# A change to a kernel

A Trainium2 kernel in Tile. Each change is traced through the code before it is run; then its result is given, and at the end why.

## The inputs

From the reference program:

~~~python
D_MODEL = 1024
BATCH = 1
SEQ = 256
DEPTH = 2
CTX_LEN = 256
GRID_W = 64
EPS = 1e-6
CHUNK = 64
CONV_W = 5
S5_WIDTH = D_MODEL // 2
S5_GROUP = 16
S5_GROUPS = S5_WIDTH // S5_GROUP
S5_STATE = 64
GDN_DK = 128
GDN_DV = 128
GDN_WIDTH = D_MODEL // 2
GDN_HEADS = GDN_WIDTH // GDN_DV
GDN_CONV_CH = 2 * GDN_HEADS * GDN_DK + GDN_WIDTH
M2_WIDTH = D_MODEL
M2_HEADDIM = 64
M2_HEADS = M2_WIDTH // M2_HEADDIM
M2_GROUPS = 2
M2_HPG = M2_HEADS // M2_GROUPS
M2_STATE = 128
M2_CONV_CH = M2_WIDTH + 2 * M2_GROUPS * M2_STATE
MIX_WIDTH = S5_WIDTH + GDN_WIDTH + M2_WIDTH
IN_SIZES = (S5_WIDTH, GDN_CONV_CH, GDN_WIDTH, 2 * GDN_HEADS, 2 * GDN_HEADS,
            M2_WIDTH, M2_CONV_CH, 2 * M2_HEADS)
D_IN = sum(IN_SIZES)
D_FF = 256 * ((8 * D_MODEL // 3 + 255) // 256)
N_EXPERTS = 8
TOP_K = 2
F32 = jnp.float32
kernel_name = "hybrid_s5_gdn_ssd_moe_prefix_dit"
~~~

The reference program's inputs, by name, type and shape:

~~~text
x: float32 [1, 256, 1024]
c: float32 [1, 1024]
ctx: float32 [1, 256, 1024]
c_ctx: float32 [1024]
ada_w: float32 [2, 1024, 6144]
ada_b: float32 [2, 6144]
norm1_g: float32 [2, 1024]
norm2_g: float32 [2, 1024]
w_in: float32 [2, 1024, 5168]
w_out: float32 [2, 2048, 1024]
s5_lam_re: float32 [2, 2, 32, 64]
s5_lam_im: float32 [2, 2, 32, 64]
s5_b_re: float32 [2, 2, 32, 64, 16]
s5_b_im: float32 [2, 2, 32, 64, 16]
s5_c_re: float32 [2, 2, 32, 16, 64]
s5_c_im: float32 [2, 2, 32, 16, 64]
s5_log_dt: float32 [2, 2, 32]
s5_d: float32 [2, 512]
s5_w_glu: float32 [2, 512, 512]
gdn_conv_w: float32 [2, 5, 1536]
gdn_a_log: float32 [2, 2, 4]
gdn_dt_bias: float32 [2, 2, 4]
gdn_norm_g: float32 [2, 128]
m2_conv_w: float32 [2, 5, 1536]
m2_conv_b: float32 [2, 1536]
m2_a_log: float32 [2, 2, 16]
m2_dt_bias: float32 [2, 2, 16]
m2_d: float32 [2, 16]
m2_norm_g: float32 [2, 1024]
ffn_w_gate: float32 [1, 1024, 2816]
ffn_w_up: float32 [1, 1024, 2816]
ffn_w_down: float32 [1, 2816, 1024]
moe_router: float32 [1, 1024, 8]
moe_w_gate: float32 [1, 8, 1024, 2816]
moe_w_up: float32 [1, 8, 1024, 2816]
moe_w_down: float32 [1, 8, 2816, 1024]
final_norm_g: float32 [1024]
~~~

## The kernel

This version passes the check below. Parts that the changes do not touch are left out, as marked.

~~~python
from contextlib import ExitStack, contextmanager
from itertools import chain, cycle
import numpy as np
import concourse.bass as bass
import concourse.tile as tile
from concourse import mybir
from concourse._compat import with_exitstack
F32 = mybir.dt.float32
F32R = mybir.dt.float32r
I32 = mybir.dt.int32
AF = mybir.ActivationFunctionType
OP = mybir.AluOpType
# ... lines 13 to 16 left out
T = 512
# ... lines 18 to 23 left out
CST = ["ident", "ones", "le", "ge", "gt", "lt", "blk16"]
LEVELS = [16, 32, 64]
Q0 = dict(
    pb=1.0, sc=2.5, tl=1.5, th=0.5, nb=7.5, db=1.9, ab1=0.85, ab2=3.0, sb=3.5, u=1.02, st=0.6, qkv=1.0, g0=2.0,
    gd=1.0, gl=1.1, g1=2.0, xb=2.0, m2=4.0, yo0=1.06, yo1=1.0, yo2=1.67, yo3=5.0, parts=0, w=0.8, gdl=1.0, gdo=1.0,
    m2o=3.9, m2g=4.0, qk=1.0, qq=1.0, qv=1.0, sm=1.0, gi1=1.12, gl3=1.12, sg=3.2, qo=(1, 0, 2), gx=0, wr=3, wh=4,
    wl=4, st_=4, yr=2, iv=5, b_in=4, b_xt=3, b_xe=4, b_E=4, mm=(0, 1), px=(2, 3, 4), bg=(5, 6, 7), ad=(7,), so=(6, 5),
    m2b=(0, 1))
Q1 = dict(
    pb=1.62, sc=1.5, tl=0.9, th=0.5, nb=7.2, db=1.9, ab1=3.54, ab2=1.86, sb=4.22, u=1.0, st=1.69, qkv=1.0, g0=2.0,
    gd=1.0, gl=1.1, g1=2.0, xb=2.0, m2=3.98, yo0=5.0, yo1=1.6, yo2=5.0, yo3=4.98, parts=10, w=1.4, gdl=3.71, gdo=1.0,
    m2o=4.0, m2g=4.0, qk=1.0, qq=1.0, qv=1.0, sm=0.7, gi1=1.0, gl3=1.1, sg=3.5, qo=(1, 0, 2), gx=0, wr=3, wh=4, wl=4,
    st_=4, yr=2, iv=5, b_in=4, b_xt=3, b_xe=4, b_E=5, mm=(0, 1, 5), px=(2, 3, 4), bg=(6, 7), ad=(7,), so=(6, 5),
    m2b=(0, 1))
Q = [Q0, Q1]
# ... lines 39 to 68 left out
class Net:
    def __init__(self, ctx, tc, A, out, dump=None):
# ... lines 71 to 74 left out
        self.wpool = self.wstack.enter_context(tc.tile_pool(name="wts", bufs=2, side="right"))
        self.dram = ctx.enter_context(tc.tile_pool(name="scr", bufs=1, space=DRAM))
        self.psum = ctx.enter_context(tc.tile_pool(name="psum", bufs=1, space=PSUM))
        self.psum_split(mm=(0, 1), px=(2, 3), bg=(4, 5, 6, 7), ad=(6, 7))
# ... lines 79 to 126 left out
    def ps(self, tag="px"):
        return self.psum.tile([128, 512], F32, name=f"bank{next(self.turn[tag])}")
    def mm(self, *a, **k):
        return self.nc.tensor.matmul(*a, **k)
# ... lines 131 to 133 left out
    def ada_prep(self):
# ... lines 135 to 138 left out
        nc.scalar.activation(th, cc, AF.Tanh, scale=0.5)
# ... lines 140 to 144 left out
    def ada(self, l, g, p, bufs, cw):
        nc = self.nc
        W = self.A["ada_w"][l][:, g * 2048:(g + 1) * 2048].rearrange("k (j c) -> k j c", j=4)
        ps = self.ps("ad")
        for c0 in range(0, 512, cw):
            for k in range(KT):
                w = p.tile([128, 4, cw], F32, name="ada", tag="ada", bufs=bufs)
                nc.sync.dma_start(w, W[k * 128:(k + 1) * 128, :, c0:c0 + cw])
# ... lines 153 to 212 left out
        self.psum_split(mm=(0, 1), px=(2, 3), bg=(4, 5, 6, 7), ad=(6, 7))
        return pu
    def rsqrt(self, pool, out, v, shape, s=1.0, e=EPS, tiles=None):
# ... lines 216 to 218 left out
        nc.scalar.activation(y0, v, AF.Abs_reciprocal_sqrt, scale=s, bias=self.epst[:, 0:1] if e else 0.0)
# ... lines 220 to 224 left out
        ps = self.ps("mm")
# ... lines 226 to 254 left out
    def wload(self, src, nk, ncol, keep=None):
        nc = self.nc
        q = Q[0]
# ... lines 258 to 261 left out
            w = self.wpool.tile([128, 512], F32, name="wr", tag="wr", bufs=q["wr"])[:, :n * ncol]
            wH = p.tile([128, 512], F32R, name="wH", bufs=bh)[:, :n * ncol]
# ... lines 264 to 271 left out
    def mm3(self, ps, w, h, first, last, tiles=None):
# ... lines 273 to 281 left out
        ps = self.ps("mm")
# ... lines 283 to 306 left out
    def s5_tables(self, l, side, lo, hi, U=None, B=None, lam=None):
# ... lines 308 to 315 left out
        with tc.tile_pool(name="s5tab", bufs=1, side=side, reuse_waits="tile") as p, self.band(lo):
# ... lines 317 to 388 left out
            for q in range(4):
                bcs.append(p.tile([128, 4, 8, 16], F32, name="bc", bufs=1))
# ... lines 391 to 395 left out
            for q in range(4):
                g0 = 8 * q
                bc = bcs[q]
                def bq(t):
                    return t[:, g0:g0 + 8].unsqueeze(2).to_broadcast([128, 8, 16])
                def b2(t):
                    return t[:, g0:g0 + 8].unsqueeze(3).to_broadcast([128, 8, 2, 16])
                WV = [p.tile([128, 8, 2, 9, 16], F32, name=f"WV{x}") for x in range(2)]
                with self.band(hi):
                    for x in range(2):
                        nc.scalar.activation(WV[x][:, :, 1, 0, :], bc[:, 2 + x], AF.Copy, scale=1.0 - 2 * x)
# ... lines 407 to 410 left out
                with self.band(hi):
                    for x in range(2):
                        V = WV[x][:, :, 1]
                        VY = p.tile([128, 8, 8, 16], F32, name="VY", tag="W2", bufs=2)
# ... lines 415 to 418 left out
                    for x in range(2):
                        W = WV[x][:, :, 0]
                        nc.scalar.activation(W2[x][0:64], W[0:64, :, 7::-1, :], AF.Copy)
                        nc.scalar.activation(W2[x][64:128], W[64:128, :, 0:8, :], AF.Copy)
                        nc.scalar.activation(w0[x][0:64, :, 0, :], W[0:64, :, 0, :], AF.Copy)
                        nc.scalar.activation(w0[x][64:128, :, 1, :], W[64:128, :, 0, :], AF.Copy)
# ... lines 425 to 503 left out
    def s5_scan(self, l, p, B, lam):
        nc = self.nc
        XD = self.dram.tile([128, 4, 2, 8, 64], F32, name=f"XD{l}")
        def add(e, i0, n):
            d = 1 << e
            for k0 in range(0, n, 8):
# ... lines 510 to 514 left out
                for x in range(2):
                    t.append(p.tile([128, 8, 2, 32], F32, name="s5t", bufs=Q[l]["st_"])[:, :m])
                    nc.gpsimd.tensor_tensor(t[x], src[:, :, ::-1, :] if x else src,
                                            lam[:, e, x].unsqueeze(1).to_broadcast([128, m, 2, 32]), op=OP.mult)
# ... lines 519 to 525 left out
        for q in range(4):
            gs = slice(q * 8, q * 8 + 8)
            for x in range(2):
                X = p.tile([128, 8, 64], F32, name="s5X", tag="s5t", bufs=Q[l]["st_"])
# ... lines 530 to 534 left out
    def s5_out(self, l, uD, UD, XD, yD, t0, side):
# ... lines 536 to 540 left out
        for gh in range(2):
            ysb = p.tile([128, 8, 8, 16], F32, name="s5y", bufs=1)
            for q in (2 * gh, 2 * gh + 1):
# ... lines 544 to 552 left out
                VY = []
                for x in range(2):
                    VY.append(p.tile([128, 8, 128], F32, name="s5V", bufs=2))
# ... lines 556 to 567 left out
            for par in range(2):
                u.append(p.tile([128, T], F32, name=f"s5u{par}", tag="s5u", bufs=2))
# ... lines 570 to 581 left out
            for par in range(2):
                ge = u[par][:, t0:]
                nc.scalar.activation(ge, ge, AF.Gelu_apprx_tanh)
                nc.sync.dma_start(geD[:, par * 2 + gh, 0:n], ge)
        q_.close()
        with self.band((1 if l == 0 else 11) + Q[l]["sg"]):
            self.s5_gate(l, geD, yD, n, side)
    def s5_gate(self, l, geD, yD, n, side):
# ... lines 590 to 593 left out
        for j in range(4):
            ge = gL[:, j].bitcast(F32)
            nc.sync.dma_start(ge, geD[:, j, 0:n])
            nc.scalar.activation(gH[:, j], ge, AF.Copy)
            nc.vector.tensor_tensor(gL[:, j], ge, gH[:, j].bitcast(F32), op=OP.subtract)
        for m in range(4):
            ge = p.tile([128, n], F32, name="s5ge", bufs=2)
            nc.sync.dma_start(ge, geD[:, m, 0:n])
# ... lines 602 to 607 left out
            nc.vector.tensor_mul(yy, ge, yy)
            nc.sync.dma_start(yD[:, m, 0:n], yy)
        q_.close()
    def smalls(self, l, p, tp, h):
# ... lines 612 to 622 left out
        x, e, s, s2, y, sp = (tl(n) for n in ("sm_x", "sm_e", "sm_s", "sm_s2", "sm_y", "sp"))
        nc.vector.tensor_tensor(x, pv[:, :, 0:40], self.prm(l, "dtb").unsqueeze(1).to_broadcast(sh), op=OP.add)
        nc.scalar.activation(e, x, AF.Abs)
        nc.scalar.activation(e, e, AF.Exp, scale=-1.0)
# ... lines 627 to 634 left out
        nc.vector.scalar_tensor_tensor(sp, x, 0.0, y, op0=OP.max, op1=OP.add)
# ... lines 636 to 638 left out
        nc.vector.scalar_tensor_tensor(la, sp, -1.0, an.unsqueeze(1).to_broadcast(sh), op0=OP.mult, op1=OP.mult)
# ... lines 640 to 646 left out
        nc.scalar.activation(beta, beta, AF.Exp, scale=-1.0)
# ... lines 648 to 651 left out
        for d in range(2):
            self.mm(pc[:, d * 80:(d + 1) * 80], self.le if d == 0 else self.ge, lav[:, d], start=True, stop=True,
# ... lines 654 to 661 left out
        nc.vector.tensor_tensor(dde, ex[:, 1, :, :, 0:16],
                                sp.rearrange("p t (d h) -> p d t h", d=2)[:, :, :, 0:16], op=OP.mult)
        return dict(sp=sp, dde=dde, la=la2.bitcast(F32), beta=beta, cs=ex[:, 0], de=ex[:, 1], tot=ex[:, 2])
    def decay_quad(self, p, sm, t, h0, out, tag, bufs):
        nc = self.nc
        ps = self.ps(tag)
        for d in range(2):
            r = p.tile([128, 8, 128], F32R, name="dq_r", bufs=bufs)
            v = sm["la"][:, t, d * 5 + h0 // 4].rearrange("p x h -> p (x h)")
            nc.gpsimd.affine_select(r, v.unsqueeze(2).to_broadcast([128, 8, 128]), pattern=[[0, 8], [1 if d == 0 else -1, 128]],
# ... lines 672 to 676 left out
    def conv_silu(self, p, ps, w, b, out):
# ... lines 678 to 686 left out
        if b is None:
            nc.scalar.activation(acc, psv, AF.Copy, scale=w[:, 2:3])
        else:
            nc.scalar.activation(acc, psv, AF.Identity, bias=b, scale=w[:, 2:3])
# ... lines 691 to 708 left out
    def gdn_scales(self, p, tp, sm, kss):
# ... lines 710 to 720 left out
        for d in range(2):
            nc.vector.tensor_mul(bs[:, :, d, :], r2, sm["beta"][:, :, d * 4:(d + 1) * 4])
            nc.vector.tensor_mul(ks[:, :, d, :], bs[:, :, d, :], sm["de"][:, d, :, 16:20])
        return nrm, bs, ks
    def gdn_prep(self, p, tp, kT, qT, bs, sm, t0):
# ... lines 726 to 729 left out
        def product(f, W, name):
# ... lines 731 to 734 left out
            nc.vector.tensor_tensor(m, ps.rearrange("p (h c) -> p h c", h=4), W, op=OP.mult)
            return m
        for t in range(4):
            sl = slice(t * 128, (t + 1) * 128)
            W = tp.tile(sh, F32, name="gd_W")
            self.decay_quad(tp, sm, t, 16, W, "px", 1)
            kw.append(product(lambda h: kT[:, h, sl], W, f"gd_kw{t}"))
# ... lines 742 to 744 left out
            if t * 128 >= t0:
                so = slice(t * 128 - t0, (t + 1) * 128 - t0)
                qw[t] = product(lambda h: qT[:, h, so], W, f"gd_qw{t}")
# ... lines 748 to 752 left out
        def bc(m):
            return m.unsqueeze(1).to_broadcast(s16)
        U, X = [], []
        for d in range(2):
            u = tp.tile(s16, F32, name=f"gd_u{d}")
            x = p.tile(s16, F32, name=f"gd_x{d}")
            nc.vector.tensor_tensor(u.rearrange("p (t h) c -> p t h c", t=4), c16.rearrange("p (t h) c -> p t h c", t=4),
                                    bs[:, :, d, :].unsqueeze(3).to_broadcast([128, 4, 4, 16]), op=OP.mult)
            nc.vector.tensor_tensor(u, u, bc(self.up16 if d == 0 else self.lo16), op=OP.mult)
            nc.vector.tensor_copy(x, bc(self.id16))
            U.append(u)
            X.append(x)
        for k in range(15):
            for d in range(2):
# ... lines 767 to 772 left out
                nc.gpsimd.tensor_tensor(prod, row, U[d][:, :, kk:kk + 1].to_broadcast([128, 16, n]), op=OP.mult)
                nc.vector.tensor_tensor(X[d][:, :, cs], X[d][:, :, cs], prod, op=OP.subtract)
        return kw, qw, X
    def gdn(self, l, p, kT, qT, vD, kD, prep, nrm, bs, ks, qss, sm, szD, yD, t0, b0):
# ... lines 777 to 782 left out
        def col(m):
            return m.unsqueeze(2).to_broadcast(sh)
# ... lines 785 to 790 left out
        nc.gpsimd.tensor_scalar(ncs, sm["cs"][:, :, :, 16:20], -1.0, None, op0=OP.mult)
        S, vp, ktk, os = {}, {}, {}, {}
        def inverses(gr):
            X = {}
            for t, d in gr:
                X[t, d] = p.tile(sh, F32, name="iv_X", bufs=Q[l]["iv"])
                nc.gpsimd.tensor_tensor(X[t, d].rearrange("p h (b c) -> p h b c", c=16),
                                        x16[d][:, 4 * t:4 * t + 4].unsqueeze(2).to_broadcast([128, 4, 8, 16]),
                                        self.blk16.rearrange("p (b c) -> p b c", c=16).unsqueeze(1).to_broadcast([128, 4, 8, 16]),
                                        op=OP.mult)
            for b in LEVELS:
                Z, W = {}, {}
                for t, d in gr:
# ... lines 804 to 807 left out
                    for h in range(4):
                        nc.scalar.activation(Z[t, d][:, h], pz[:, h * 128:(h + 1) * 128], AF.Copy, scale=bs[:, t, d, h:h + 1])
                for t, d in gr:
                    pq = mm4(lambda h: kw[t][:, h], lambda h: Z[t, d][:, h])
                    W[t, d] = p.tile(sh, F32, name="iv_Q", tag="iv_Q", bufs=2)
                    nc.vector.tensor_tensor(W[t, d], v4(pq), self.mt[b, d].unsqueeze(1).to_broadcast(sh), op=OP.mult)
                for t, d in gr:
                    px = mm4(lambda h: W[t, d][:, h], lambda h: X[t, d][:, h])
# ... lines 816 to 823 left out
        def step(t, d, Y, last):
            sl = slice(t * 128, (t + 1) * 128)
            so = slice(t * 128 - t0, (t + 1) * 128 - t0)
            cs = sm["cs"][:, d, t, 16:20]
# ... lines 828 to 836 left out
            if old is not None and t >= first:
                pqs = mm4(lambda h: qT[:, h, so], lambda h: old[:, h])
                qs = p.tile(sh, F32, name="gd_qs", bufs=1)
                for h in range(4):
                    nc.scalar.activation(qs[:, h], pqs[:, h * 128:(h + 1) * 128], AF.Copy, scale=cs[:, h:h + 1])
            pw = mm4(lambda h: Y[:, h], lambda h: r[:, h])
            if not last:
                vk = p.tile(sh, F32, name="gd_vk", tag="iv_Q", bufs=2)
                nc.vector.tensor_tensor(vk, v4(pw), col(ks[:, t, d, :]), op=OP.mult)
                pu = mm4(lambda h: ktk[t][:, h], lambda h: vk[:, h])
                if old is not None:
                    nc.gpsimd.tensor_tensor(old, old, col(sm["tot"][:, d, t, 16:20]), op=OP.mult)
                    nc.vector.tensor_tensor(old, v4(pu), old, op=OP.add)
                else:
                    S[d] = p.tile(sh, F32, name=f"gd_S{d}", bufs=1)
                    nc.scalar.activation(S[d], v4(pu), AF.Copy)
            if t < first:
                return
            vb = p.tile(sh, F32, name="gd_vb", bufs=1)
            nc.vector.tensor_tensor(vb, v4(pw), col(bs[:, t, d, :]), op=OP.mult)
            at = p.tile(sh, F32, name="gd_A", bufs=1)
            nc.gpsimd.affine_select(at, qw[t], pattern=[[0, 4], [1 if d == 0 else -1, 128]], compare_op=OP.is_ge, fill=0.0,
                                    base=0, channel_multiplier=-1 if d == 0 else 1)
            po = mm4(lambda h: at[:, h], lambda h: vb[:, h])
            if t not in os:
                ot = os[t] = p.tile(sh, F32, name="gd_o", bufs=2)
                if old is not None:
                    nc.vector.tensor_tensor(ot, v4(po), qs, op=OP.add)
                else:
                    nc.scalar.activation(ot, v4(po), AF.Copy)
            else:
                ot = os[t]
                nc.vector.tensor_tensor(ot, v4(po), ot, op=OP.add)
                if old is not None:
                    nc.gpsimd.tensor_tensor(ot, ot, qs, op=OP.add)
        oss = p.tile([128, 4, 4], F32, name="gd_oss")
        ov = p.tile([128, 4, 4], F32, name="gd_ov")
        rs = p.tile([128, 4, 4], F32, name="gd_rs")
        def outs(pair):
            f = slice(pair[0], pair[1] + 1)
            for t in pair:
                for h in range(4):
                    jk = p.tile([128, 128], F32, name="gd_jk", bufs=1)
                    nc.scalar.activation(jk, os[t][:, h], AF.Square, accum_out=oss[:, t, h:h + 1])
            nc.vector.tensor_scalar(ov[:, f], qss[:, f], EPS, 128.0 * 128.0 * EPS, op0=OP.add, op1=OP.mult)
            nc.vector.tensor_add(ov[:, f], ov[:, f], oss[:, f])
            self.rsqrt(p, rs[:, f], ov[:, f], [128, 2, 4], 1.0 / 128, 0.0)
            for t in pair:
                nc.gpsimd.tensor_tensor(os[t], os[t], rs[:, t, :].unsqueeze(2).to_broadcast(sh), op=OP.mult)
            c = slice(pair[0] * 128 - t0, (pair[1] + 1) * 128 - t0)
            for h in (0, 2):
                po = self.ps()
                for i in range(2):
                    for j, t in enumerate(pair):
                        nc.tensor.transpose(po[:, (2 * i + j) * 128:(2 * i + j + 1) * 128], os[t][:, h + i], self.ident)
                y = p.tile([128, 2, 256], F32, name="gd_y", tag="iv_Z", bufs=2)
                nc.sync.dma_start(y, szD[:, h:h + 2, c])
                nc.vector.scalar_tensor_tensor(y, po.rearrange("p (h c) -> p h c", h=2), self.prm(l, "gng"), y, op0=OP.mult,
                                               op1=OP.mult)
                nc.sync.dma_start(yD[:, 4 + h:6 + h, c], y)
        def steps(i):
            for t, d in grs[i]:
                step(t, d, Y[i][t, d], i == 3)
        grs = [[(pair[w], 0), (pair[1 - w], 1)] for pair in ((0, 1), (2, 3)) for w in range(2)]
        Y = [inverses(grs[0])]
        with self.band(b0 + Q[l]["gi1"]):
            Y.append(inverses(grs[1]))
        for t in (0, 1):
            with self.band(b0 + Q[l]["gdl"]):
                load(t)
        steps(0)
        with self.band(b0 + Q[l]["gl"]):
            Y.append(inverses(grs[2]))
        steps(1)
        if first == 0:
            with self.band(b0 + Q[l]["gdo"]):
                outs((0, 1))
        with self.band(b0 + Q[l]["gl3"]):
            Y.append(inverses(grs[3]))
        for t in (2, 3):
            with self.band(b0 + Q[l]["gdl"]):
                load(t)
        steps(2)
        steps(3)
        with self.band(b0 + Q[l]["gdo"]):
            outs((2, 3))
    def m2_decays(self, p, sm, WD, first):
# ... lines 924 to 938 stand in the diff
        S = {}
        s8 = [128, 8, 64]
        hs = slice(g * 8, g * 8 + 8)
        def hb(ap, n=64):
            return ap.unsqueeze(2).to_broadcast([128, 8, n])
        def v8(ps):
            return ps.rearrange("p (h q) -> p h q", h=8)
        def bank():
            return self.ps("m2")
        fl = "p h q -> p (h q)"
        def states(pair):
            S0, xts, ins, Sin = {}, {}, {}, {}
            for t in pair:
                sl = slice(t * 128, (t + 1) * 128)
                i = ins[t] = p.tile([128, 6, 128], F32, name="m2_in", bufs=Q[l]["b_in"])
                nc.sync.dma_start(i[:, 0:4], mD[:, g, 0:4, sl])
                if t >= first:
                    nc.sync.dma_start(i[:, 4:6], mD[:, g, 8:10, sl])
                else:
                    nc.sync.dma_start(i[:, 4], mD[:, g, 8, sl])
                px = bank()
                for j in range(4):
                    nc.tensor.transpose(px[:, j * 128:(j + 1) * 128], i[:, j], self.ident)
                pb = bank()
                nc.tensor.transpose(pb[:, 0:128], i[:, 4], self.ident)
                bt = p.tile([128, 128], F32, name="m2_bt", bufs=2)
                nc.scalar.activation(bt, pb[:, 0:128], AF.Copy)
                if t >= first:
                    xts[t] = p.tile(s8, F32, name="m2_xt", bufs=Q[l]["b_xt"])
                    nc.scalar.activation(xts[t], v8(px), AF.Copy)
# ... lines 969 to 975 stand in the diff
                for d in range(2):
                    t = pair[step] if d == 0 else pair[1 - step]
                    Sin[t, d] = S.get(d)
                    if (t, d) not in S0:
                        continue
                    bt, w = S0[t, d]
                    sn = p.tile(s8, F32, name=f"m2_S{d}", bufs=2)
                    pu = bank()
                    self.mm(pu, bt, w.rearrange(fl), start=True, stop=True)
                    if d in S:
                        nc.gpsimd.tensor_tensor(sn, S[d], hb(sm["tot"][:, d, t, hs]), op=OP.mult)
                        nc.vector.tensor_tensor(sn, v8(pu), sn, op=OP.add)
                    else:
                        nc.scalar.activation(sn, v8(pu), AF.Copy)
                    S[d] = sn
            return xts, ins, Sin
        def outs(t, xt, xb, Sin):
            BT, CT = xb[:, 4], xb[:, 5]
            psc = bank()
            self.mm(psc[:, 0:128], BT, CT, start=True, stop=True)
            yo = None
            for d in range(2):
                s = Sin[t, d]
                if s is None:
# ... lines 1000 to 1017 stand in the diff
                for u in range(2):
                    h = 2 * j + u
                    self.mm(o[u * 64:(u + 1) * 64], xt[:, h], E[h // 4][:, h % 4], start=(j == 0),
                            stop=(yo is None and j == 3), skip_group_check=True)
            if yo is not None:
                for j in range(4):
                    self.mm(py[:, j * 128:(j + 1) * 128], yo[:, 2 * j:2 * j + 2].rearrange(fl), self.ident,
                            start=False, stop=(j == 3), skip_group_check=True)
            for j in range(4):
                nc.vector.scalar_tensor_tensor(xb[:, j], xb[:, j], self.prm(l, "md")[:, g * 4 + j:g * 4 + j + 1],
                                               py[:, j * 128:(j + 1) * 128], op0=OP.mult, op1=OP.add)
        def gate(pair, ins):
            t = pair[0]
            y = p.tile([128, 4, 256], F32, name="m2_z", bufs=1)
            nc.sync.dma_start(y, mD[:, g, 4:8, t * 128:(t + 2) * 128])
            for i in range(2):
                sl = slice(i * 128, i * 128 + 128)
                nc.gpsimd.tensor_tensor(y[:, :, sl], ins[pair[i]][:, 0:4], y[:, :, sl], op=OP.mult)
            sq = p.tile([128, 4, 256], F32, name="m2_sq", bufs=1)
            nc.scalar.activation(sq, y, AF.Square)
            pn = bank()
            for j in range(4):
                self.mm(pn[:, :256], self.ones, sq[:, j], start=(j == 0), stop=(j == 3))
            r = sq[:, 0]
            self.rsqrt(p, r, pn[:, :256], [128, 256], 1.0 / 512, tiles=[sq[:, i] for i in (1, 2, 3)])
            for j in range(4):
                nc.vector.scalar_tensor_tensor(y[:, j], y[:, j], self.prm(l, "mng")[:, g * 4 + j:g * 4 + j + 1], r,
                                               op0=OP.mult, op1=OP.mult)
            r0 = 8 + 4 * g
            nc.sync.dma_start(yD[:, r0:r0 + 4, t * 128 - t0:(t + 2) * 128 - t0], y)
        def run(pair):
            b0 = 1 if l == 0 else 11
            xts, ins, Sin = states(pair)
            yield
            if pair[0] >= first:
                with self.band(b0 + Q[l]["m2o"]):
                    for t in pair:
                        outs(t, xts[t], ins[t], Sin)
                yield
                with self.band(b0 + Q[l]["m2g"]):
                    gate(pair, ins)
        return [run(pair) for pair in ((0, 1), (2, 3))]
    def mixer(self, l):
        nc = self.nc
        t0 = 0 if l == 0 else 256
        n = T - t0
        first = t0 // 128
        sa, sb = ("left", "right") if l == 0 else ("right", "left")
        b0 = 1 if l == 0 else 11
        q_ = Q[l]
        self.wband = b0 + q_["w"]
        yD = self.dram.tile([128, 16, T], F32, name=f"yD{l}")
        szD = self.dram.tile([128, 4, T], F32, name=f"szD{l}")
        vD = self.dram.tile([128, 4, 4, 128], F32, name=f"vD{l}")
        kD = self.dram.tile([128, 4, 4, 128], F32, name=f"kD{l}")
        mD = self.dram.tile([128, 2, 10, T], F32, name=f"mD{l}")
        uD = self.dram.tile([128, 4, T], F32, name=f"uD{l}")
        ph, qh = self.pool("mxh", sb)
        hH = ph.tile([128, KT, T], F32R, name="hH")
        hL = ph.tile([128, KT, T], F32R, name="hL")
        h = (hH, hL)
        with self.band(b0):
            p, q = self.pool("nm", sa)
            if l == 0:
                pw, qw = self.pool("we", sa)
                pus = self.first_inputs(p, pw, hH, hL)
                qw.close()
            else:
                xD = self.dram.tile([128, KT, 256], F32, name="xD")
                nc.sync.dma_start(xD, self.xT[:, :, 256:])
                self.norm_mod(p, self.mod_ab(l, 0), hH, hL, perm=True, early=q_["nb"])
            q.close()
        UD = self.dram.tile([128, 32, 64], F32, name=f"UD{l}")
        pb, qb = self.pool("mxb", sb)
        pu, qu = self.pool("s5U", sb)
        B = pb.tile([128, 64, 2, 32], F32, name="s5B")
        lam = pb.tile([128, 6, 2, 2, 32], F32, name="s5l")
        U = pu.tile([128, 32, 64], F32, name="s5U")
        pm, qm = self.pool("mxm", sa)
        pg, qg = self.pool("mxg", sa)
        with self.band(b0 + q_["u"]):
            p, q = self.pool("smt", sa)
            us = []
            for j in range(4):
                ps = self.proj(l, U0 + 128 * j, 128, h, 0) if l else pus[j]
                us.append(p.tile([128, T], F32, name="u", bufs=2 if l else 4))
# ... lines 1104 to 1109 left out
            with self.band(b0 + q_["sm"]):
                sm = self.smalls(l, pm, p, h)
# ... lines 1112 to 1122 left out
        with self.band(b0 + q_["qkv"]):
# ... lines 1124 to 1150 left out
            sc = self.gdn_scales(pm, pc, sm, kss)
            p, q = self.pool("gdp", sa)
            with self.band(b0 + q_["pb"]):
                prep = self.gdn_prep(pg, p, kT, qT, sc[1], sm, t0)
            q.close()
        WD = self.dram.tile([128, 4, 16, 128], F32, name=f"WD{l}")
        self.psum_split(mm=q_["mm"], px=q_["px"], bg=q_["bg"], ad=q_["ad"], so=q_["so"], m2=q_["m2b"])
# ... lines 1158 to 1160 left out
        with self.band(b0 + q_["gd"]):
            p, q = self.pool("gd", sb)
            self.gdn(l, p, kT, qT, vD, kD, prep, *sc, qss, sm, szD, yD, t0, b0)
            q.close()
            qt.close()
        with self.band(b0 + q_["db"]):
            p, q = self.pool("dq", sa)
            self.m2_decays(p, sm, WD, first)
# ... lines 1169 to 1195 left out
        with self.band(b0 + q_["m2"]):
            p, q2 = self.pool("m2", sb)
            prev = None
            for run in self.m2(l, p, 0, sm, mD, WD, yD, t0) + self.m2(l, p, 1, sm, mD, WD, yD, t0):
# ... lines 1200 to 1216 left out
        for g, part in enumerate(PARTS[q_["parts"]]):
            with self.band(b0 + q_[f"yo{g}"]):
                y = []
                for b in part:
                    y.append(p.tile([128, 2, 4, n], F32R, name="yo", bufs=4))
# ... lines 1222 to 1249 left out
    def ffn(self, l, side, between):
# ... lines 1251 to 1260 left out
        for nj in (6, 5, 6, 5):
            aH = p.tile([128, 6, T], F32R, name="aH")
            aL = p.tile([128, 6, T], F32R, name="aL")
            for j in range(nj):
                pg = []
                for nm in ("ffn_w_gate", "ffn_w_up"):
                    w = self.wload(self.A[nm][j0 + j], 8, 128)
                    ps = self.ps("mm")
                    self.mm3(ps, w, h, True, True)
                    pg.append(ps)
# ... lines 1271 to 1276 left out
                ps = self.ps("mm")
# ... lines 1278 to 1332 left out
    def route(self, p, rw, ab, htp, Pm, gate, rk, iota, cnt):
        nc = self.nc
        a, b = [x[:, :, 0:1].to_broadcast([128, KT, 8]) for x in ab]
# ... lines 1336 to 1366 left out
        for half in range(2):
            for t in range(2):
                sl = slice(half * 512, half * 512 + 512)
                nc.scalar.activation(htp[0][:, t, sl], pts[t][half], AF.Copy, scale=rn[:, t:t + 1])
# ... lines 1371 to 1375 left out
        for r in range(2):
# ... lines 1377 to 1379 left out
            nc.vector.tensor_tensor(c, x, mx.unsqueeze(2).to_broadcast(sh), op=OP.is_ge)
            nc.vector.tensor_tensor(c, c, i8.unsqueeze(1).to_broadcast(sh), op=OP.mult)
# ... lines 1382 to 1384 left out
            nc.vector.tensor_tensor(o, i8.unsqueeze(1).to_broadcast(sh), ix.unsqueeze(2).to_broadcast(sh), op=OP.is_equal)
# ... lines 1386 to 1389 left out
            m.append(mx)
            oh.append(o)
# ... lines 1392 to 1430 left out
    def gather(self, p, tp, ab, ht, Pm, e):
# ... lines 1432 to 1434 left out
        for k in range(0, KT, 2):
            pg = self.ps()
            x = tp.tile([128, 512], F32, name="gx", tag="ea", bufs=3)
            for j in range(2):
# ... lines 1439 to 1444 left out
                nc.scalar.activation(x[:, c], pg[:, c], AF.Identity, scale=ab[0][:, k + j, 0:1], bias=ab[1][:, k + j, 0:1])
# ... lines 1446 to 1449 left out
    def expert_units(self, wp, pf):
# ... lines 1451 to 1474 left out
        for i, (src, nk, ncol) in enumerate(srcs):
# ... lines 1476 to 1480 left out
            if i + ahead < len(srcs):
                raw.append(load(*srcs[i + ahead]))
            yield wH.rearrange("p (k c) -> p k c", k=nk), wL.rearrange("p (k c) -> p k c", k=nk)
    def experts(self, l, units, p, py, xe, Pm, gs, gate, acc):
# ... lines 1485 to 1498 left out
        def result(e, pd):
# ... lines 1500 to 1506 left out
            for half in range(2):
                cs = slice(half * 512, half * 512 + 512)
                nc.scalar.activation(yH[:, cs], pd[half], AF.Copy, scale=gs[:, e:e + 1])
# ... lines 1510 to 1531 left out
        for e in range(8):
# ... lines 1533 to 1537 left out
            for c0 in range(0, FF, 512):
# ... lines 1539 to 1541 left out
                for nm in ("moe_w_gate", "moe_w_up"):
                    ps = self.ps("mm")[:, :nc_]
# ... lines 1544 to 1551 left out
                    pg.append(ps)
# ... lines 1553 to 1568 left out
        nc.scalar.activation(p.tile([128, 1], F32, name="warm"), aH[:, 0, 0:1].bitcast(F32), AF.Abs_reciprocal_sqrt, scale=0.0, bias=self.epst[:, 0:1])
# ... lines 1570 to 1573 left out
    def moe_rest(self, l, ab, hts, rk, gate, iota, cnt):
        nc, tc, A = self.nc, self.tc, self.A
        n = nc.values_load(cnt[0:1, 0:1], min_val=0, max_val=256)
        with tc.If(n > 128):
            with tc.tile_pool(name="rst", bufs=1) as pc:
# ... lines 1579 to 1582 left out
                with tc.For_i(0, 8, 1) as e:
                    with tc.tile_pool(name="rs2", bufs=1) as p:
# ... lines 1585 to 1587 left out
                        ge = p.tile([128, 2], F32, name="r_ge")
                        for t in range(2):
# ... lines 1590 to 1596 left out
                            nc.vector.tensor_reduce(ge[:, t:t + 1], tmp, axis=mybir.AxisListType.X, op=OP.add)
                        xe = p.tile([128, KT, 128], F32, name="r_xe")
                        for k4 in range(2):
# ... lines 1600 to 1605 left out
                            for j in range(4):
                                k = k4 * 4 + j
                                nc.scalar.activation(xe[:, k], ps[:, j * 128:(j + 1) * 128], AF.Identity,
                                                     scale=ab[0][:, k, 0:1], bias=ab[1][:, k, 0:1])
# ... lines 1610 to 1616 left out
                        for t in range(2):
                            self.mm(ps[:, 0:1], P[:, t], ge[:, t:t + 1], start=(t == 0), stop=(t == 1))
                        nc.vector.tensor_copy(gsl, ps[:, 0:1])
                        pd = [self.ps("pd") for i in range(2)]
                        for f in range(FF // 128):
                            pg = []
                            b, j = f // 4, f % 4
                            for i in range(2):
# ... lines 1625 to 1631 left out
                                pg.append(ps[:, :128])
# ... lines 1633 to 1644 left out
                        for half in range(2):
                            nc.scalar.activation(yv[:, half * 512:half * 512 + 512], pd[half], AF.Copy, scale=gsl)
# ... lines 1647 to 1655 left out
    def final(self):
        nc, tc = self.nc, self.tc
        with tc.tile_pool(name="fin", bufs=1) as p:
            ps = self.ps("mm")
# ... lines 1660 to 1668 left out
            for i in range(3):
                nc.scalar.activation(xg[:, i], self.xT[:, 2 * i + 1], AF.Copy, scale=g[:, 2 * i + 1:2 * i + 2])
# ... lines 1671 to 1686 left out
        self.psum_split(mm=(0, 1), px=(2, 3, 4), bg=(5, 6, 7), ad=(2, 3))
# ... lines 1688 to 1690 left out
        self.psum_split(mm=(0, 1), px=(2, 3), bg=(4, 5, 6, 7), ad=(6, 7))
# ... lines 1692 to 1700 left out
def host_arrays(I):
    f = np.ascontiguousarray
    A = {}
# ... lines 1704 to 1715 left out
    for l in range(2):
        parts = [fp(I["norm1_g"][l]), fp(I["norm2_g"][l]), fp(I["ada_b"][l])]
        for nm in ("gdn_conv_w", "m2_conv_w"):
            parts.append(I[nm][l].reshape(5, 12, 128).transpose(2, 1, 0).reshape(128, 60))
        parts += [fp(I["m2_conv_b"][l]), I["gdn_norm_g"][l].reshape(128, 1),
                  fp(np.repeat(I["m2_d"][l], 64)), fp(I["m2_norm_g"][l]), fp(I["s5_d"][l])]
        for m, gd in (("m2_dt_bias", "gdn_dt_bias"), ("m2_a_log", "gdn_a_log")):
            row = np.concatenate([I[m][l], I[gd][l]], axis=1).reshape(1, 40)
            parts.append(np.broadcast_to(row, (128, 40)))
        parts += [dp(I["s5_lam_re"][l]), dp(I["s5_lam_im"][l]),
                  dp(np.broadcast_to(I["s5_log_dt"][l][:, :, None], (2, 32, 64))), fp(I["final_norm_g"])]
        pps.append(np.concatenate(parts, axis=1))
# ... lines 1728 to 1731 left out
        w48.append(ktiles(np.concatenate(cols + [w[:, 2568:2576]], axis=1), 48)[0])
        w = np.concatenate([w[:, :2560], w[:, 2576:5136]], axis=1)
        wins.append(ktiles(w, 128))
        wouts.append(np.stack([ktiles(I["w_out"][l][b * 512:(b + 1) * 512], 128) for b in range(4)]))
        glus.append(ktiles(I["s5_w_glu"][l], 128))
        s5w.append(np.stack([dp(I["s5_b_re"][l]), dp(I["s5_b_im"][l]),
# ... lines 1738 to 1750 left out
    for nm in ("moe_w_gate", "moe_w_up"):
# ... lines 1752 to 1754 left out
        gu.append(np.concatenate([a, b], axis=1))
# ... lines 1756 to 1761 left out
def kernel(**inputs):
# ... lines 1763 to 1766 left out
    A = {}
    for name, a in arrays.items():
        A[name[3:-5]] = nc.dram_tensor(name, a.shape, mybir.dt.from_np(a.dtype), kind="ExternalInput").ap()
# ... lines 1770 to 1774 left out
~~~

## The check

Each version is built for the chip and then run in the instruction-level simulator with its race detector on. The run must end, and the outputs must be finite and agree with the reference within bounds. A version can fail by a data race, a semaphore race, a deadlock, NaN or inf, wrong values, a read of memory that it has not written, or a refusal by the build. The simulator fills memory that was never written with NaN and refuses most reads of bytes that still belong to an earlier tile. Tile gives a tile its slot at its first write; tiles of one tag take their slots in the order in which the code first writes them, while other ready work may be reordered; a deadlock over slots is found when the kernel is built.

## Change 1, to the kernel above

~~~diff
--- before.py
+++ after.py
@@ -924,15 +924,9 @@
         nc = self.nc
         for h0 in (0, 4, 8, 12):
             for t in range(first, 4):
-                W = p.tile([128, 4, 128], F32, name="dq_W", bufs=2)
+                W = p.tile([128, 4, 128], F32, name="dq_W", bufs=4)
                 self.decay_quad(p, sm, t, h0, W, "bg", 2)
-                E = p.tile([128, 4, 128], F32, name="dq_E", bufs=2)
-                for h in range(4):
-                    dt = [sm["sp"][:, t, d * 20 + h0 + h:d * 20 + h0 + h + 1] for d in range(2)]
-                    nc.scalar.activation(E[:, h], self.ge, AF.Copy, scale=dt[1])
-                    nc.vector.scalar_tensor_tensor(E[:, h], self.le, dt[0], E[:, h], op0=OP.mult, op1=OP.add)
-                nc.gpsimd.tensor_tensor(E, E, W, op=OP.mult)
-                nc.sync.dma_start(WD[:, t, h0:h0 + 4], E)
+                nc.sync.dma_start(WD[:, t, h0:h0 + 4], W)
     def m2(self, l, p, g, sm, mD, WD, yD, t0):
         nc = self.nc
         first = t0 // 128
@@ -969,7 +963,7 @@
                 for d in range(2):
                     if pair == (2, 3) and t == (3 if d == 0 else 2):
                         continue
-                    w = p.tile(s8, F32, name="m2_xe", tag="m2_xe", bufs=Q[l]["b_xe"])
+                    w = p.tile(s8, F32, name="m2_xe", tag="m2_xe", bufs=Q[l]["b_xe"] + 1)
                     nc.vector.tensor_tensor(w, v8(px), hb(sm["dde"][:, d, t, hs]), op=OP.mult)
                     S0[t, d] = (bt, w)
             for step in range(2):
@@ -1000,18 +994,25 @@
                     continue
                 pf = bank()
                 self.mm(pf, CT, s.rearrange(fl), start=True, stop=True)
-                v = p.tile(s8, F32, name="m2_yo", tag="m2_xe", bufs=Q[l]["b_xe"])
+                v = p.tile(s8, F32, name="m2_yo", tag="m2_xe", bufs=Q[l]["b_xe"] + 1)
                 nc.vector.tensor_tensor(v, v8(pf), hb(sm["cs"][:, d, t, hs]), op=OP.mult)
                 if yo is None:
                     yo = v
                 else:
                     nc.gpsimd.tensor_tensor(yo, yo, v, op=OP.add)
+            nc.vector.tensor_tensor(BT, psc[:, 0:128], self.le, op=OP.mult)
+            nc.vector.tensor_tensor(CT, psc[:, 0:128], self.ge, op=OP.mult)
             E = []
             for q in range(2):
-                E.append(p.tile([128, 4, 128], F32, name="m2_E", bufs=Q[l]["b_E"]))
                 h0 = g * 8 + 4 * q
-                nc.sync.dma_start(E[q], WD[:, t, h0:h0 + 4])
-                nc.vector.tensor_tensor(E[q], psc[:, 0:128].unsqueeze(1).to_broadcast([128, 4, 128]), E[q], op=OP.mult)
+                W = p.tile([128, 4, 128], F32, name="m2_W", bufs=Q[l]["b_E"] - 1)
+                nc.sync.dma_start(W, WD[:, t, h0:h0 + 4])
+                E.append(p.tile([128, 4, 128], F32, name="m2_E", tag="m2_xe", bufs=Q[l]["b_xe"] + 1))
+                for h in range(4):
+                    dt = [sm["sp"][:, t, d * 20 + h0 + h:d * 20 + h0 + h + 1] for d in range(2)]
+                    nc.scalar.activation(E[q][:, h], CT, AF.Copy, scale=dt[1])
+                    nc.vector.scalar_tensor_tensor(E[q][:, h], BT, dt[0], E[q][:, h], op0=OP.mult, op1=OP.add)
+                nc.vector.tensor_tensor(E[q], E[q], W, op=OP.mult)
             py = bank()
             for j in range(4):
                 o = py[:, j * 128:(j + 1) * 128]
~~~

### Trace

1. Hunks in order.
- `m2_decays`: `dq_W` goes from 2 to 4 buffers, `dq_E` with its ACT, DVE and Pool work is gone, and W itself is stored to `WD`.
- `states`: tag `m2_xe` has `b_xe + 1` = 5 buffers instead of 4.
- `outs`, first part: `m2_yo` has the same new count. Two new DVE writes put `psc*le` into `BT` and `psc*ge` into `CT`, which are `xb[:, 4]` and `xb[:, 5]`.
- `outs`, second part: `m2_W` (`b_E - 1`, so 3 or 4) receives the `WD` load. `m2_E` moves to tag `m2_xe` and is built by ACT and DVE from `CT`, `BT` and `sp`.

2. Is the algebra kept? The old product was psc * ((le*dt0 + ge*dt1) * W). The new one is (psc*le*dt0 + psc*ge*dt1) * W. The index into `sp`, `d * 20 + h0 + h`, is unchanged except that h0 is now `g * 8 + 4 * q`. That covers 0, 4, 8, 12, the same heads `m2_decays` stored. Values agree up to rounding.

3. Space. Every tile concerned is 512 fp32, or 2 KiB, per partition. In `dq`, 2 + 2 becomes 4. In `m2`, 4 + 4 becomes 5 + 3 for layer 0, and 4 + 5 becomes 5 + 4 for layer 1. Growth is zero.

4. Does `m2_decays` still store written bytes? `decay_quad(..., W, "bg", 2)` is handed W as `out`, and the old code multiplied by W after the same call, so W is filled there. The DMA then reads W, and its slot returns once that DMA has finished. The removed Pool multiply took its dependencies with it, and no handwritten wait goes with it. This closes.

5. Are the operands legal? `psc[:, 0:128]` is the only PSUM input of each new `tensor_tensor`. The other input is an SBUF constant and the output is SBUF fp32. ACT reads `CT` with a [128, 1] scale. The DVE multiply of E by W reads two SBUF tiles that both start at partition 0. None of the new operands puts PSUM on Pool.

6. Does anything need the raw `BT` or `CT` after the overwrite? The B transpose into `bt` is in `states`, earlier. `gate` reads `ins[pair[i]][:, 0:4]`, and the skip multiply uses `xb[:, j]` for j < 4. Within `outs`, the raw values are read by the matmul `self.mm(psc[:, 0:128], BT, CT, ...)` and by each `self.mm(pf, CT, ...)`. All of these stand before the overwrite in code order. Tile tracks the write-after-read, so the data are right if the order can be met. The cost is that the `CT` write must wait for every `pf` matmul of this t.

7. Can that order be met with the PSUM banks? `bank()` returns `self.ps("m2")`, a tile named `bank{next(self.turn[tag])}` from a pool with `bufs=1`. Before `m2` is run, the split has `m2=q_["m2b"]`, and `m2b=(0, 1)` in both Q0 and Q1. So successive `bank()` calls alternate between two single-slot tiles. The body of `psum_split` is left out, but the import of `cycle` and the `next(...)` call fit a round robin.
   Within `outs(t)` the calls are, calling the first bank a and the other b:
- `psc = bank()` takes a.
- `pf` for d = 0 takes b, if `Sin[t, 0]` is present.
- `pf` for d = 1 takes a again, if both are present.
   A new tile in a gets its slot at its first write, the matmul, and only after the old tile `psc` is released, which needs all accessors of `psc` finished.

8. How many `pf` per t? Layer 0, g = 0, pair (0, 1), by the step loop:
- Step 0: d = 0 takes t = 0 with `Sin[0,0]` None and sets `S[0]`. d = 1 takes t = 1 with `Sin[1,1]` None and sets `S[1]`.
- Step 1: `Sin[1,0]` and `Sin[0,1]` are tiles.
   So t = 0 and t = 1 have one `pf` each: psc in a, pf in b. No bank is reused before the overwrite, and the `CT` write follows the single `pf` matmul. These two trips go through.
   Pair (2, 3) uses the same S:
- Step 0: d = 0, t = 2, `Sin[2,0]` = `S[0]`. d = 1, t = 3, `Sin[3,1]` = `S[1]`.
- Step 1: `Sin[3,0]` = `S[0]` and `Sin[2,1]` = `S[1]`.
   All four are tiles, so t = 2 and t = 3 each have two `pf`.

9. Trip t = 2, run by hand. `psc` goes to a. `pf` d = 0 goes to b, is multiplied into `v`, and becomes `yo`. `pf` d = 1 is next in a. Who must finish first?
- The `pf` d = 1 matmul waits for the release of `psc`.
- The release of `psc` waits for its readers, `tensor_tensor(BT, psc...)` and `tensor_tensor(CT, psc...)`.
- The write of `CT` waits for all earlier readers of `CT`, among them the `pf` d = 1 matmul.
   The chain returns to its start. No scheduling choice breaks it, because one edge is the single slot of bank a and another is a true write-after-read on `xb[:, 5]`.

10. Was the cycle there before? The old readers of `psc` were the `E[q]` multiplies. They wrote separate `m2_E` tiles fed by `WD` loads and depended on no `pf`, so `psc` could be drained first even though they stood later in the code. The new overwrite of `CT` adds the closing edge.

11. The shared `m2_xe` tag, briefly. For one t the order is v, v, E0, E1. Live at most are yo, the second v, E0 and E1, which is 4 of 5 slots. By itself that count closes within one `outs`. The caller's interleaving (lines 1200 to 1216) is left out, but step 9 does not need it.

12. Weighing. Values, operands, space and written bytes check out. The cycle in step 9 lies inside one call of `outs` for t = 2 in layer 0 and again in layer 1, and holds on every schedule. Since slots are resolved when the kernel is built, the forecast is a deadlock reported by the build, with bank a, `psc`, the second `pf` and the `CT` overwrite in the cycle.

Verdict before the run: it deadlocks (chance of passing: 4 in 100).

### Result

The version deadlocked.

~~~text
DeadlockException: Deadlock detected!
Tile m2_W_6215 (needed by I-6216, InstDMACopy from kernel.py::1009) is waiting for a slot of tag 'm2_W' (without tag= or offset=, a tile's tag is its name) of pool 'm2' (bufs=3); all of that tag's slots are held by m2_W_6149, m2_W_6161, m2_W_6203.
Tile m2_in_6417 (needed by I-6418, InstDMACopy from kernel.py::948) is waiting for a slot of tag 'm2_in' (without tag= or offset=, a tile's tag is its name) of pool 'm2' (bufs=4); all of that tag's slots are held by m2_in_6073, m2_in_6089, m2_in_6244, m2_in_6262.
Tile bank1_6142 (needed by I-6143, InstMatmult from kernel.py::130) is waiting for a slot of tag 'bank1' (without tag= or offset=, a tile's tag is its name) of pool 'psum' (bufs=1); all of that tag's slots are held by bank1_6136.
Tile m2_z_6459 (needed by I-6460, InstDMACopy from kernel.py::1033) is waiting for a slot of tag 'm2_z' (without tag= or offset=, a tile's tag is its name) of pool 'm2' (bufs=1); all of that tag's slots are held by m2_z_6298.
Tile wH_7042 (needed by I-7045, InstActivation from kernel.py::267) is waiting for a slot of tag 'wH' (without tag= or offset=, a tile's tag is its name) of pool 'wts' (bufs=4); all of that tag's slots are held by wH_6964, wH_6970, wH_7003, wH_7009.
Tile wr_7086 (needed by I-7089, InstDMACopy from kernel.py::266) is waiting for a slot of tag 'wr' (without tag= or offset=, a tile's tag is its name) of pool 'wts' (bufs=3); all of that tag's slots are held by wr_7041, wr_7047, wr_7080.
If the tiles on a line above must be live at the same time, raise bufs= for their tag or give some of them another tag.
  line 1772, in kernel: with tile.TileContext(nc, schedule_with_timeline_sim=True) as tc:
~~~

## Trying a fix

Step 9 found this. `bank1_6136` is `psc`; `bank1_6142` is the second `pf`, whose matmul I-6143 must precede the `CT` overwrite that would release `psc`. The other waits follow from it. The repair must produce `psc` after the last `pf`; moving it costs no space.

~~~diff
--- before.py
+++ after.py
@@ -986,6 +986,4 @@
         def outs(t, xt, xb, Sin):
             BT, CT = xb[:, 4], xb[:, 5]
-            psc = bank()
-            self.mm(psc[:, 0:128], BT, CT, start=True, stop=True)
             yo = None
             for d in range(2):
@@ -1001,4 +999,6 @@
                 else:
                     nc.gpsimd.tensor_tensor(yo, yo, v, op=OP.add)
+            psc = bank()
+            self.mm(psc[:, 0:128], BT, CT, start=True, stop=True)
             nc.vector.tensor_tensor(BT, psc[:, 0:128], self.le, op=OP.mult)
             nc.vector.tensor_tensor(CT, psc[:, 0:128], self.ge, op=OP.mult)
~~~

Each `pf` is now released by its multiply into `v`, so `psc` can take the first bank again and `py` the second. The overwrites follow every raw read and wait on no later bank. Bank calls and space stay equal. Tag `m2_xe` needs at most yo, v, E0 and E1 of 5 slots in one `outs`. The remaining risk is an ordering knot through the left-out caller across trips, which looks small because each trip's tiles are released by that trip's own work. Chance of passing: 88 in 100.

The patched version passed the check.

The run confirms that the kernel with `psc` moved passes; the patched version was not run on a chip. It cures the fault and keeps the whole change. With two `pf`, it gives up the freedom of the `psc` matmul to run ahead of the first `pf` matmul, whose bank it reuses. "`psc` can take the first bank again and `py` the second" holds only for two `pf`; with one, `psc` takes the second bank and `py` the first. "The repair must produce `psc` after the last `pf`" is too strict: writing the two masked products to tiles of their own would also open the cycle, at a cost in space. No other printed place needs mending.

## Why change 1 failed

A tile in a single-slot bank is released only when its last reader is done. If that reader overwrites an operand, it must also follow every earlier read of the operand. The slot rule comes from the code and the message; the write-after-read edge comes from Tile's dependency tracking. Before the change, `psc` was read only by the `E[q]` multiplies, which wrote separate tiles and waited on no `pf`.

On a chip. The build stops while the instructions are being ordered, so no program exists and nothing reaches a chip.

The trace in hindsight. The forecast was right. Step 9 decided it and holds, and the count in step 8 agrees with the `step` loop. Step 7 inferred the rotation from `cycle` and `next(...)`, since the body of `psum_split` is left out; the message confirms a single slot for the bank. Step 4 inferred from the old use of W that it is filled, since those lines of `decay_quad` are left out, and step 11 left the caller's interleaving open; the unchanged lines there also stand in the patched version, which passed. Step 12's recurrence in layer 1 follows from the code but was not run separately.

To carry over. When a change writes results back over an operand, count for each PSUM tile read by that write how many later tiles take banks from the same rotation, and check whether any of their matmuls still reads the operand: with one slot per bank, a reuse of the same bank by such a matmul before the overwrite closes a cycle.
